# A change to a kernel

A Trainium2 kernel in Tile. Each change is traced through the code before it is run; then its result is given, and at the end why.

## The inputs

From the reference program:

~~~python
D_MODEL = 1024
BATCH = 1
SEQ = 256
DEPTH = 1
ATT_HEADS = 8
ATT_HEAD_DIM = 128
ATT_WIDTH = ATT_HEADS * ATT_HEAD_DIM
MOBA_BLOCK = 256
MOBA_TOPK = 3
Q_CHUNK = 128
ROPE_THETA = 500000.0
ROPE_DIM = ATT_HEAD_DIM // 4
GDN_HEADS = 8
GDN_KDIM = 128
GDN_VDIM = 128
GDN_KWIDTH = GDN_HEADS * GDN_KDIM
GDN_VWIDTH = GDN_HEADS * GDN_VDIM
CONV_WIDTH = 4
GDN_CHUNK = 64
EPS = 1e-6
NEG = -1e30
IN_SPLITS = [ATT_WIDTH, ATT_WIDTH, ATT_WIDTH, ATT_WIDTH,
             GDN_KWIDTH, GDN_KWIDTH, GDN_VWIDTH, GDN_VWIDTH,
             GDN_HEADS, GDN_HEADS,
             D_MODEL, D_MODEL]
IN_COLS = int(sum(IN_SPLITS))
IN_OFFSETS = [int(o) for o in np.cumsum(IN_SPLITS)[:-1]]
PLE_DIM = 256
MLA_HEADS = 8
MLA_NOPE_DIM = 64
MLA_ROPE_DIM = 32
MLA_V_DIM = 64
Q_LORA_RANK = 384
KV_LORA_RANK = 256
SB_HEADS = 8
SB_HEAD_DIM = 64
MLA_WIDTH = MLA_HEADS * MLA_V_DIM
SB_WIDTH = SB_HEADS * SB_HEAD_DIM
MIX_WIDTH = MLA_WIDTH + SB_WIDTH
ROPE_THETA_2 = 10000.0
Q_BLOCK = 128
def setup_inputs(seed=0):
    out = dict(first_inputs(seed))
    for name, value in second_inputs(seed + 1).items():
        if name != "x":
            out[name + "_2"] = value
    return out
def setup_inputs(seed=0):
    import zlib
    import numpy as np
    out = dict(_drawn_inputs(seed))
    spreads = {}
    factors = {'b_router_2': 2.797, 'b_gu_2': 8.0, 'b_dn_2': 8.0, 'g_ple_2': 22.497}
    for name, (base, spread) in spreads.items():
        noise = np.random.default_rng([zlib.crc32(name.encode()), seed]).standard_normal(out[name].shape)
        drawn = base * np.exp(spread * noise) if base else spread * noise
        out[name] = __import__('jax').numpy.asarray(drawn.astype(out[name].dtype))
    for name, factor in factors.items():
        out[name] = (out[name] * factor).astype(out[name].dtype)
    return out
~~~

## The kernel

This version passes the check below. Parts that the changes do not touch are left out, as marked.

~~~python
from contextlib import ExitStack
import concourse.bass as bass
import concourse.tile as tile
from concourse import mybir
from concourse._compat import with_exitstack
F32 = mybir.dt.float32
F32R = mybir.dt.float32r
I32 = mybir.dt.int32
U32 = mybir.dt.uint32
AF = mybir.ActivationFunctionType
ALU = mybir.AluOpType
AX = mybir.AxisListType
P = 128
S = 256
D = 1024
# ... lines 16 to 18 left out
def _consts():
# ... lines 20 to 34 left out
    for s in LEVELS:
        even = np.array([j for j in range(P) if (j // s) % 2 == 0])[None, :]
        lv.append((r // s == even // s + 1))
    cols["levels"] = np.concatenate(lv, 1)
    half = 16
    inv = np.power(np.float32(500000.0), -np.arange(half, dtype=np.float32) * np.float32(2.0 / 32))
# ... lines 41 to 46 left out
    off, at = {}, 0
# ... lines 48 to 54 left out
def tile_net(ctx: ExitStack, tc: tile.TileContext, a: dict, dbg=None):
    nc = tc.nc
    V, A, G, T, SY = nc.vector, nc.scalar, nc.gpsimd, nc.tensor, nc.sync
    dbg = dbg or {}
    cst = ctx.enter_context(tc.tile_pool(name="cst", bufs=1))
    st = ctx.enter_context(tc.tile_pool(name="st", bufs=1))
    sm = ctx.enter_context(tc.tile_pool(name="sm", bufs=4))
    hres = cst.tile([P, 2, D], F32, name="hres")
    xsrc = a["x"][0].rearrange("(t p) d -> p t d", p=P)
    SY.dma_start(hres[:, 0], xsrc[:, 0])
    cuts = [0, _COFF["iota"][0], _COFF["ones"][0], _CARR.shape[1]]
    ctab = [cst.tile([P, cuts[i + 1] - cuts[i]], F32, name=f"C{i}") for i in range(2)]
    SY.dma_start(ctab[0], a["const"][:, :cuts[1]])
    def cc(k):
        o, n = _COFF[k]
# ... lines 70 to 109 stand in the diff
            r_ = raw[i] if i < len(raw) else rows_piece(W, i)
            if i < wide:
                hi, lo = r_ if isinstance(r_, tuple) else piece(None, 4, 512, r_)
                pcs.append([(hi[:, k], lo[:, k]) for k in range(4)])
            else:
                pcs.append([])
                for q in range(2):
                    h_ = w.tile([P, 2, 512], F32R, name="w4")
                    l_ = w.tile([P, 2, 512], F32R, name="w4")
                    split(h_, l_, r_[:, q * 1024:(q + 1) * 1024].rearrange("p (k n) -> p k n", k=2))
                    pcs[-1] += [(h_[:, k], l_[:, k]) for k in range(2)]
        for t in range(2):
            ts = slice(t * P, (t + 1) * P)
            for nh in range(2):
                ps = pp.tile([P, 512], F32, name=name)
                for k in range(8):
                    hi, lo = pcs[2 * nh + k // 4][k % 4]
                    T.matmul(ps, xh[:, k, ts], hi, start=k == 0, stop=False)
                    T.matmul(ps, xh[:, k, ts], lo, start=False, stop=False)
                    T.matmul(ps, xl[:, k, ts], hi, start=False, stop=k == 7)
                evac(t, nh, ps)
    def proj_tok_g(pp, w, xh, xl, nk, n, evac, raw=None):
        ps = [pp.tile([P, 512], F32, name="pm") for _ in range(2)]
        step = min(nk, 2048 // n)
        for k0 in range(0, nk, step):
            kc = min(step, nk - k0)
            hi, lo = piece(w[k0 * P:(k0 + kc) * P], kc, n, raw and raw[k0 // step])
            for t in range(2):
                ts = slice(t * P, (t + 1) * P)
                for k in range(kc):
                    first, last = k0 + k == 0, k0 + k == nk - 1
                    T.matmul(ps[t][:, :n], xh[:, k0 + k, ts], hi[:, k], start=first, stop=False)
                    T.matmul(ps[t][:, :n], xh[:, k0 + k, ts], lo[:, k], start=False, stop=False)
                    T.matmul(ps[t][:, :n], xl[:, k0 + k, ts], hi[:, k], start=False, stop=last)
# ... lines 144 to 147 left out
    def proj_tok_first(pp, w, xh, xl, n, evac, between, raw=(None, None)):
        step = 2048 // n
        pcs = [piece(w[k0 * P:min(k0 + step, 8) * P], min(step, 8 - k0), n, raw[k0 // step]) for k0 in (0, step)]
        for t in range(2):
            ts = slice(t * P, (t + 1) * P)
            ps = pp.tile([P, 512], F32, name="pm")
            for k in range(8):
                hi, lo = (x_[:, k % step] for x_ in pcs[k // step])
                T.matmul(ps[:, :n], xh[:, k, ts], hi, start=k == 0, stop=False)
                T.matmul(ps[:, :n], xh[:, k, ts], lo, start=False, stop=False)
                T.matmul(ps[:, :n], xl[:, k, ts], hi, start=False, stop=k == 7)
# ... lines 159 to 161 left out
    def proj_T_g(pp, w, xh, xl, nk, evac, raw=None):
        ps = [pp.tile([P, 512], F32, name="pm") for _ in range(2)]
        for k0 in range(0, nk, 4):
            hi, lo = piece(w[k0 * P:(k0 + 4) * P], 4, 512, raw and raw[k0 // 4])
            for b in range(2):
                for j in range(2):
                    ns = slice((2 * b + j) * P, (2 * b + j + 1) * P)
                    o = ps[b][:, j * 256:(j + 1) * 256]
                    for k in range(4):
                        first = k0 + k == 0 and j == 0
                        last = k0 + k == nk - 1 and j == 1
                        T.matmul(o, hi[:, k, ns], xh[:, k0 + k], start=first, stop=False)
                        T.matmul(o, hi[:, k, ns], xl[:, k0 + k], start=False, stop=False)
                        T.matmul(o, lo[:, k, ns], xh[:, k0 + k], start=False, stop=last)
# ... lines 176 to 179 left out
    def drain(g):
        for _ in g:
# ... lines 182 to 186 left out
    def together(fill, gens, per=2.5):
        gens = list(gens)
        while True:
            alive = []
            for g in gens:
                for r in g:
                    alive.append(g)
                    break
            gens = alive
            t = 0.0
            while fill is not None and (t < per or not gens):
                r = next(fill, None)
                if r is None:
# ... lines 200 to 202 left out
                else:
                    gens.append(r)
            if fill is None and not gens:
                return
    class Pool:
        def __init__(self, pool, **bufs):
            self.pool, self.bufs = pool, bufs
        def tile(self, shape, dt, name):
            return self.pool.tile(shape, dt, name=name, bufs=self.bufs[name])
    class Pair:
        def __init__(self, w):
            self.t = [w.tile([P, 4, S], F32R, name="w4") for _ in range(2)]
        def __getitem__(self, key):
            _, c, sl = key if len(key) == 3 else (*key, slice(None))
            return self.t[c // 4][:, c % 4, sl]
        def part(self, c0, n, sl=slice(None)):
# ... lines 219 to 226 stand in the diff
        def part(self, c0, n, sl=slice(None)):
            return self.t[:, c0:c0 + n, sl]
    class View:
        def __init__(self, pair, c0):
            self.p, self.c0 = pair, c0
# ... lines 232 to 239 left out
    def transpose(out, in_):
        k = in_.shape[0]
        T.transpose(out, in_, ident[:k, :k])
# ... lines 243 to 246 left out
    def split(hi, lo, src, by=None):
        A.copy(hi, src)
        (by or V).tensor_tensor(lo, src, hi.bitcast(F32), ALU.subtract)
# ... lines 250 to 252 left out
    SY.dma_start(v0, a["pre_norm_w"].rearrange("o (c p) -> (o c) p", p=P))
    SY.dma_start(hres[:, 1], xsrc[:, 1])
# ... lines 255 to 258 left out
    def norm_T(wk, pm, x, gname, xh, xl, tiles=(0, 1)):
        us = {}
        for t in tiles:
            ss = sm.tile([P, 1], F32, name="n_ss")
            u = us[t] = wk.tile([P, D], F32, name="w4")
            A.activation(u, x[:, t], AF.Square, accum_out=ss)
            r = rsqrt(ss, 1, 1.0 / D, EPS, "n_r")
            V.tensor_scalar(u, x[:, t], r[:, :1], None, ALU.mult)
        for t in tiles:
            for b in range(2):
                ps = pm.tile([P, 4, P], F32, name="pm")
# ... lines 270 to 273 left out
                ts = slice(t * P, (t + 1) * P)
                split(xh.part(4 * b, 4, ts), xl.part(4 * b, 4, ts), uT)
    def softmax_T(wk, pm, heads, qT, kT, scale, normalise, res):
# ... lines 277 to 286 left out
                ps = pm.tile([P, per, kn], F32, name="pm")
# ... lines 288 to 301 left out
        PT = []
        dst = [wk.tile([P, 4, P], F32, name="w2") for _ in range(3)]
        for i, (pr, k0) in enumerate(((p0, 0), (p1, 0), (p1, P))):
            ps = pm.tile([P, 4, P], F32, name="pm")
# ... lines 306 to 318 left out
    keep = Pool(ctx.enter_context(tc.tile_pool(name="keep", bufs=1)), w4=4)
    ORDER = "01kstvo"
    cp = ctx.enter_context(ExitStack())
    pp = cp.enter_context(tc.tile_pool(name="pp", bufs=4, space=bass.MemoryType.PSUM))
    with ExitStack() as c1:
        wk = c1.enter_context(tc.tile_pool(name="wk", bufs=1))
        pm = c1.enter_context(tc.tile_pool(name="ps", bufs=4, space=bass.MemoryType.PSUM))
# ... lines 326 to 329 left out
        ps = pm.tile([P, P], F32, name="pm")
        transpose(ps[:, :8], v0)
        V.tensor_copy(vT[:, :8], ps[:, :8])
        xh = Pair(w)
        xl = Pair(w)
        norm_T(w, pm, x, "pre_norm_w", xh, xl)
        ctab.append(wk.tile([P, cuts[3] - cuts[2]], F32, name="C2"))
# ... lines 337 to 340 left out
        rows = [("conv_w", 96), ("gdn_norm_w", 1), ("g_cq_2", 3), ("g_ckv_2", 2),
                ("g_out_mla_2", 4), ("g_out_sb_2", 4), ("g_attn_2", 8), ("g_ple_2", 8)]
        vr = wk.tile([P, P], F32, name="vrow1")
        at = 0
        for n, k in rows:
            voff[n] = 8 + at
            src = a[n]
            src = src.rearrange("o t (c p) -> (o t c) p", p=P) if n == "conv_w" else src.rearrange("o (c p) -> (o c) p", p=P)
            SY.dma_start(vr[at:at + k], src)
            at += k
        ps = pm.tile([P, P], F32, name="pm")
# ... lines 352 to 396 left out
        def decays():
            hi, lo = piece(w_in[:, 8192:8208], 8, 16)
            ps = pp.tile([16, 256], F32, name="pm")
# ... lines 400 to 407 left out
            ps = pm.tile([P, 2, 16], F32, name="pm")
# ... lines 409 to 423 left out
            ps = pm.tile([P, 4, 8], F32, name="pm")
# ... lines 425 to 434 left out
        def conv_half(hh, res):
            for i in range(3):
                cv = w.tile([P, 4, S], F32, name="w4")
                def ev(b, ps, i=i, cv=cv):
# ... lines 439 to 460 left out
            ps = pm.tile([P, 4, P], F32, name="pm")
# ... lines 462 to 466 left out
        def gdn_half(hh, cq, ck, cv):
            hs = slice(hh * 4, hh * 4 + 4)
# ... lines 469 to 509 left out
                    ps = pm.tile([P, 2, 2, P], F32, name="pm")
# ... lines 511 to 526 left out
            for li, s in enumerate(LEVELS):
                ev = [Ts[t].rearrange("p h (b o s) -> p h b o s", o=2, s=s)[:, :, :, 0] for t in range(2)]
                ys, pss = [], []
                for t in range(2):
                    ps = pm.tile([P, 4, 64], F32, name="pm")
# ... lines 532 to 539 left out
                        ps = pm.tile([P, 4, 64], F32, name="pm")
# ... lines 541 to 545 left out
                    ps = pm.tile([P, 4, 64], F32, name="pm")
# ... lines 547 to 595 left out
        def attn_proj(hh, tok):
            for i, nm in enumerate("qkv"):
                z = w.tile([P, 2, 4, P], F32, name="w4")
                def ev(t, ps, z=z, nm=nm):
# ... lines 600 to 607 left out
        def attn_half(hh, tok):
# ... lines 609 to 618 left out
            PT, _ = res[0]
# ... lines 620 to 625 left out
            ps = pm.tile([P, 4, P], F32, name="pm")
# ... lines 627 to 631 left out
        def z_half(base, hh, res):
            sz = w.tile([P, 4, S], F32, name="w4")
            def ev(b, ps):
# ... lines 635 to 639 left out
        def gate_half(br, hh, res):
            gt = w.tile([P, 4, S], F32, name="w4")
            def ev(b, ps):
# ... lines 643 to 670 left out
        for br, (sz, wn) in enumerate(((sza, "w_branch_a"), (szb, "w_branch_b"))):
# ... lines 672 to 675 left out
            for hh in range(2):
                def ev(b, ps, br=br, hh=hh):
# ... lines 678 to 695 left out
        def ev(t, nh, ps):
# ... lines 697 to 709 left out
        xh = Pair(keep)
        xl = Pair(keep)
# ... lines 712 to 739 left out
                ps = pm.tile([P, 4, P], F32, name="pm")
# ... lines 741 to 746 left out
        def lora(g):
            def ev(t, ps):
# ... lines 749 to 763 left out
                    ps = pm.tile([P, 4, P], F32, name="pm")
# ... lines 765 to 772 left out
                ps = pm.tile([P, 4, 64], F32, name="pm")
# ... lines 774 to 781 left out
        def stick(g, qsT, ksT):
# ... lines 783 to 787 left out
            for par in range(2):
                rs = slice(64 * par, 64 * par + 64)
                hs = slice(2 * par, 2 * par + 2)
                z0 = pm.tile([P, 2, S], F32, name="pm")
                z1 = pm.tile([P, 2, P], F32, name="pm")
# ... lines 793 to 798 left out
                for z, sp, ls in ((z0, sp0[:, hs], ls0[:, hs]), (z1, sp1[:, hs], ls1[:, hs])):
# ... lines 800 to 802 left out
                    zz = w.tile([P, 2, S], F32, name="w2")[:, :, :z.shape[2]]
# ... lines 804 to 813 left out
                ps = pm.tile([P, 2, S], F32, name="pm")
# ... lines 815 to 819 left out
            ps = pm.tile([P, 4, P], F32, name="pm")
# ... lines 821 to 827 left out
            for t in range(2):
                ps = pm.tile([P, 4, 64], F32, name="pm")
                for j in range(4):
                    hs = slice((4 * g + j) * 64, (4 * g + j) * 64 + 64)
# ... lines 832 to 837 left out
        wo, pcs, acc, turned, ready, vs = [], [], [], [], [], []
        def out_T(src, t, c0_, gname):
# ... lines 840 to 846 left out
            ps = pm.tile([P, 4, P], F32, name="pm")
# ... lines 848 to 852 left out
            split(mh.part(c0_, 4, ts), ml.part(c0_, 4, ts), uT)
        def out_part(t, nh, hi, lo, c0_):
            ts = slice(t * P, (t + 1) * P)
            mh, ml = turned
            ps = acc[2 * t + nh]
            for k in range(4):
                T.matmul(ps, mh[:, c0_ + k, ts], hi[:, k], start=c0_ + k == 0, stop=False)
                T.matmul(ps, mh[:, c0_ + k, ts], lo[:, k], start=False, stop=False)
                T.matmul(ps, ml[:, c0_ + k, ts], hi[:, k], start=False, stop=c0_ + k == 7)
        def out_first():
            while len(ready) < 2:
                yield 0.0
            turned.extend(Pair(keep) for _ in range(2))
# ... lines 866 to 868 left out
            pcs.extend(piece(None, 4, 512, w_) for w_ in wo[:2])
            acc.extend(pp.tile([P, 512], F32, name="pm") for _ in range(4))
# ... lines 871 to 873 left out
        def fill2():
            proj_tok_first(pp, w_in2[:, 0:384], xh, xl, 384, lambda t, ps: A.copy(cq[:, t], ps),
                           lambda: norm_T(w, pm, hres, "g_attn_2", xh, xl, (1,)))
            yield latent(cq, 384, 0, "g_cq_2")
            yield from proj_tok_g(pp, w_in2[:, 384:672], xh, xl, 8, 288, lambda t, ps: A.copy(ckv[:, t], ps))
# ... lines 879 to 882 left out
            yield from proj_T_g(pp, w_in2[:, 672:1184], xh, xl, 8, lambda b, ps: A.activation(qsT[:, 2 * b:2 * b + 2], ps, AF.Copy, scale=SC))
            for c_ in ORDER:
                if c_ == "0":
                    yield from lora(0)
                    yield mla(0)
                elif c_ == "1":
                    yield from lora(1)
                    yield mla(1)
                elif c_ == "k":
                    yield from proj_T_g(pp, w_in2[:, 1184:1696], xh, xl, 8, lambda b, ps: A.copy(ksT[:, 2 * b:2 * b + 2], ps))
                elif c_ == "v":
                    v_ = w.tile([P, 2, 512], F32, name="w4")
                    yield from proj_tok_g(pp, w_in2[:, 1696:2208], xh, xl, 8, 512, lambda t, ps: A.copy(v_[:, t], ps))
                    vs.append(v_)
                elif c_ == "s":
                    yield stick(0, qsT, ksT)
# ... lines 899 to 904 stand in the diff
        for t in range(2):
# ... lines 906 to 918 stand in the diff
    wdn = a["w_dn_2"].rearrange("o e d f -> (o e d) f")
    EMB = 12
    def pieces(units):
# ... lines 922 to 942 stand in the diff
            if not r:
                r.append(nc.values_load(ap, engines=[mybir.EngineType.SP], min_val=0, max_val=NE - 1) * D)
            return r[0]
        return row
    with ExitStack() as c3:
        kp = c3.enter_context(tc.tile_pool(name="kp", bufs=1))
# ... lines 949 to 962 left out
        bguT = kp.tile([P, NE, 16], F32, name="bguT")
        lgs = [kp.tile([P, NE], F32, name="lg", bufs=2) for _ in range(2)]
        m8 = [kp.tile([P, 8], F32, name="m8", bufs=2) for _ in range(2)]
# ... lines 966 to 969 left out
        def place(i):
            col = lambda x, y: lambda t: (x if i < NS else y)[:, t, i:i + 1]
            bias = lambda: bguT[:, i]
            v = [col(vm_, vp)] + [lambda t: vo[:, t:t + 1]] * (i == DBL)
            return dict(v=v, g=col(gate, gp), bias=lambda: bguT[:, i],
                        row=(lambda: i * D) if i < NS else in_register(eidi[0:1, i:i + 1]))
        def unit(ps_, i):
            return dict(places=ps_, at=i)
        def kind(b):
            return "pair" if len(b["places"]) == 2 else "double" if len(b["places"][0]["v"]) == 2 else "single"
        def rows_of(b):
            return [(v, p["g"]) for p in b["places"] for v in p["v"]]
        with ExitStack() as c4:
            wk = c4.enter_context(tc.tile_pool(name="wk3", bufs=1))
            pm = c4.enter_context(tc.tile_pool(name="pm3", bufs=4, space=bass.MemoryType.PSUM))
            gmo = wk.tile([P, D], F32, name="gmo")
            SY.dma_start(gmo, a["g_moe_2"].broadcast_to([P, D]))
            brt = wk.tile([P, NE], F32, name="brt")
            SY.dma_start(brt, a["b_router_2"].broadcast_to([P, NE]))
            wr = wk.tile([P, 8, NE], F32, name="wr")
            SY.dma_start(wr, a["w_router_2"][0].rearrange("(k p) e -> p k e", p=P))
# ... lines 991 to 999 stand in the diff
                if len(units[-1]["places"]) == 1 and len(units) > 1 and DBL not in (i, i - 1):
                    units[-1]["places"].append(places[i])
# ... lines 1002 to 1008 stand in the diff
            ssq = sm.tile([P, 2, 2], F32, name="po_ss")
            def turn(t, b):
                hs = slice(b * 512, b * 512 + 512)
                V.tensor_tensor(us[t][:, hs], hres[:, t, hs], gmo[:, hs], ALU.mult)
                ps = pm.tile([P, 4, P], F32, name="pm")
                for j in range(4):
                    transpose(ps[:, j], us[t][:, (4 * b + j) * P:(4 * b + j + 1) * P])
                A.copy(uTs[t][:, 4 * b:4 * b + 4], ps)
                sq = wk.tile([P, 512], F32, name="sq")
                A.activation(sq, hres[:, t, hs], AF.Square, accum_out=ssq[:, t, b:b + 1])
                if b:
                    s1 = sm.tile([P, 1], F32, name="po_s1")
                    V.tensor_tensor(s1, ssq[:, t, 0:1], ssq[:, t, 1:2], ALU.add)
                    rr.append(rsqrt(s1, 1, 1.0 / D, EPS, "n_r"))
            def choose(t):
                lg = lgs[t]
                ps = pm.tile([P, NE], F32, name="pm")
# ... lines 1026 to 1029 left out
                f8 = wk.tile([P, 8], F32, name="f8", bufs=2)
                V.max(m8[t], lg)
                V.max_index(i8, m8[t], lg)
                V.tensor_copy(f8, i8)
# ... lines 1034 to 1046 stand in the diff
                    o = hres[:, t, nh * 512:nh * 512 + 512]
                    V.tensor_tensor(o, o, acc[2 * t + nh], ALU.add)
                    late.append((t, nh))
                    if len(late) > 1:
                        turn(*late.pop(0))
            turn(*late.pop(0))
            if "h2" in dbg:
                SY.dma_start(dbg["h2"].rearrange("(t p) d -> p t d", p=P), hres)
# ... lines 1055 to 1057 left out
            ps = pm.tile([P, 3, NE], F32, name="pm")
# ... lines 1059 to 1066 left out
            for t in range(2):
                ut.append(keep.tile([P, D], F32, name="w4"))
# ... lines 1069 to 1097 left out
        def changes():
# ... lines 1099 to 1111 left out
            x3 = wk.tile([P, NE, 16], F32, name="sw", bufs=4)
            V.tensor_tensor(x3, bguT, bc(o0, 16), ALU.mult)
            e = kp.tile([P, 16], F32, name="e16")
            V.tensor_reduce(e, x3.rearrange("p e c -> p c e"), AX.X, ALU.add)
            V.tensor_tensor(x3, bc(o0, 16), bm(bguT[:, DBL], NE), ALU.mult)
            V.tensor_tensor(bguT, bguT, bc(n0, 16), ALU.mult)
            V.tensor_tensor(bguT, bguT, x3, ALU.add)
            V.tensor_copy(bguT[:, DBL], e)
# ... lines 1120 to 1138 left out
        wk = c3.enter_context(tc.tile_pool(name="wk4", bufs=1))
        ph = c3.enter_context(tc.tile_pool(name="ph", bufs=4, space=bass.MemoryType.PSUM))
        pm = c3.enter_context(tc.tile_pool(name="pm4", bufs=4, space=bass.MemoryType.PSUM))
        def mm(*x_, **y_):
            return tc.keep_in_program_order(T.matmul(*x_, **y_))
        def turn_(out, in_):
            k = in_.shape[0]
            return tc.keep_in_program_order(T.transpose(out, in_, ident[:k, :k]))
        def gather(b):
            vs = [v for v, _ in rows_of(b)]
            nb = len(vs)
            dd = wk.tile([P, 2, 2, 64], F32, name="dd", bufs=2)
            for t in range(2):
                for i in range(nb):
                    V.tensor_scalar(dd[:, t, i], iota, vs[i](t), None, ALU.is_equal)
            b["xs"] = wk.tile([P, 8, P], F32, name="xs", bufs=2)
            n = nb * 64
            yield
# ... lines 1157 to 1163 stand in the diff
                yield
        def scatter_rows(b):
            dg = wk.tile([P, 2, 2, 64], F32, name="dg", bufs=1)
            rs = rows_of(b)
# ... lines 1168 to 1172 left out
            ps = pm.tile([P, 2, P], F32, name="pm")
            for t in range(2):
                turn_(ps[:, t], dg[:, t].rearrange("p a s -> p (a s)"))
# ... lines 1176 to 1180 left out
        def activation(b, z):
            kd = kind(b)
            n = 1 if kd == "single" else 2
            m = 8 // n
            if z < n:
                gl = []
# ... lines 1187 to 1194 stand in the diff
                            turn_(ps[:, c_], h)
                    gl.append(ps)
                for i in range(2):
                    ps = gl[i]
                    g = gl[i] = wk.tile([P, m, 64 * n], F32, name="sw", bufs=4)
                    cs = slice(i * 8 + z * m, i * 8 + z * m + m)
                    if kd == "pair":
                        bi = bguT[:, b["at"]:b["at"] + 2, cs].rearrange("p e c -> p c e")
                        bi = bi[:, :, :, None].broadcast_to([P, m, 2, 64])
                        V.tensor_tensor(g.rearrange("p c (e s) -> p c e s", e=2), ps.rearrange("p c (e s) -> p c e s", e=2), bi, ALU.add)
                    else:
                        V.tensor_tensor(g, ps, bc(b["places"][0]["bias"]()[:, cs], 64 * n), ALU.add)
# ... lines 1207 to 1215 left out
                b["act"].append(act)
                yield
        def gated(b, yp, room):
            b["y"] = yh, yl = [wk.tile([P, D], F32R, name=nm, bufs=nb) for nm, nb in (room or (("yh", 1), ("yl", 1)))]
            for n_ in range(2):
                ns = slice(n_ * 512, n_ * 512 + 512)
                A.activation(yh[:, ns], yp[n_], AF.Copy, scale=b["gs"])
                V.scalar_tensor_tensor(yl[:, ns], yp[n_], b["gs"], yh[:, ns].bitcast(F32), ALU.mult, ALU.subtract)
        def combine(b, tiles=(0, 1)):
            for t in tiles:
                pss = [pm.tile([P, 512], F32, name="pm") for _ in range(2)]
                for nh in range(2):
                    ns = slice(nh * 512, nh * 512 + 512)
                    for i, y in enumerate(b["y"]):
                        mm(pss[nh], b["oh"][:, t], y[:, ns], start=i == 0, stop=i == 1)
                for nh in range(2):
                    o = hres[:, t, nh * 512:nh * 512 + 512]
# ... lines 1233 to 1260 stand in the diff
                    sl = slice(j * 512, j * 512 + 512)
                    if kd == "double":
                        mm(o, x(None, chunk), ws[0][:, z, sl], start=chunk == 0, stop=chunk == nchunks - 1)
                        continue
                    for i in range(2):
                        if kd == "pair":
# ... lines 1267 to 1274 stand in the diff
            def start(g):
                next(g, None)
                todo.append(g)
# ... lines 1278 to 1281 left out
            def after(i):
                todo.extend(f(nxt) for f in more.get(i, ()))
# ... lines 1284 to 1287 left out
            for i in range(n + 1):
                if i < n:
                    b = units[i]
                    kd = kind(b)
# ... lines 1292 to 1303 stand in the diff
                        (V.tensor_copy if j // 2 else A.copy)(b["hs"][j // 2][:, j % 2 * 512:j % 2 * 512 + 512], hp[j])
                    for u_ in units[i + 2:i + 3] if i else units[1:3]:
                        start(gather(u_))
                    sc = scatter_rows(b)
                    next(sc)
                    todo += [activation(b, 0), sc, activation(b, 1)]
                if i:
                    b = units[i - 1]
                    kd = kind(b)
                    act = b["act"]
                    m = 8 // len(act)
                    half = lambda t_, c_: t_[:, c_ % m]
# ... lines 1316 to 1325 stand in the diff
                        done.append(b)
                    else:
                        todo.append(combine(b))
# ... lines 1329 to 1332 left out
        def load_biases(nxt):
            bdn.extend(wk.tile([P, 512], F32, name="bdn", bufs=2) for _ in range(2))
# ... lines 1335 to 1337 left out
        def biases(nxt):
            gT = wk.tile([P, 2, P], F32, name="gT")
            ps = pm.tile([P, 2, P], F32, name="pm")
            for t in range(2):
                turn_(ps[:NE, t], gate[:, t])
            V.tensor_copy(gT[:NE], ps[:NE])
            yield
            for nh in range(2):
                for t in range(2):
                    ns = slice(nh * 512, nh * 512 + 512)
                    ps = pm.tile([P, 512], F32, name="pm")
                    mm(ps, gT[:NE, t], bdn[nh][:NE], start=True, stop=True)
                    V.tensor_tensor(hres[:, t, ns], hres[:, t, ns], ps, ALU.add)
                    yield
        bdn, nov = [], []
        def blocks(nxt):
# ... lines 1354 to 1362 stand in the diff
                    cur = wk.tile([P, 2, 2], F32, name="cur")
                    oh = wk.tile([P, NE], F32, name="oh")
                    x1 = wk.tile([P, NE], F32, name="x1")
                    bs = wk.tile([P, 2], F32, name="bs")
                    jf = wk.tile([P, 1], F32, name="jf")
                    V.tensor_copy(jf, iota16[:, bass.ds(jv, 1)])
# ... lines 1369 to 1384 left out
                    ej = nc.values_load(ji[0:1, 1:2], engines=[mybir.EngineType.SP], min_val=0, max_val=NE - 1)
                    bi = bias_of(ej)
                    one = [unit([dict(row=lambda: ej * D, v=[lambda t: cur[:, 0, t:t + 1]],
# ... lines 1388 to 1395 stand in the diff
            nc.gpsimd.dma_start(emb[0], a["p_2"][0, 0].rearrange("(t p) d -> p t d", p=P))
            yield
        def embed(nxt):
            pt = emb[0]
            w_ = nxt()
# ... lines 1401 to 1407 stand in the diff
            pv.extend(keep.tile([P, D], F32, name="w4") for _ in range(2))
            for t in range(2):
                for nh in range(2):
                    ps = pm.tile([P, 512], F32, name="pm")
                    for k in range(2):
                        mm(ps, pT[:, k, t * P:(t + 1) * P], w_[:, k, nh * 512:nh * 512 + 512], start=k == 0, stop=k == 1)
                    A.copy(pv[t][:, nh * 512:nh * 512 + 512], ps)
                    yield
        first = [lambda nxt, g=g: g() for g in (chosen, gates, changes, overflow)]
        last = run(units, order, ready, {-1: first, 2: [load_biases], 3: [biases], 4: [blocks], 6: [load_embed], EMB - 1: [embed]})
# ... lines 1418 to 1432 stand in the diff
            s1 = sm.tile([P, 1], F32, name="po_s1")
            V.tensor_tensor(s1, ssq[:, t, 0:1], ssq[:, t, 1:2], ALU.add)
            return rsqrt(s1, 1, 1.0 / D, EPS, "n_r")
        for t in range(2):
            ts = slice(t * P, (t + 1) * P)
            drain(combine(last, (t,)))
            for b in range(2):
                ps = pm.tile([P, 4, P], F32, name="pm")
                for j in range(4):
                    transpose(ps[:, j], hres[:, t, (4 * b + j) * P:(4 * b + j + 1) * P])
                uT = wk.tile([P, 4, P], F32, name="sw", bufs=4)
                V.tensor_tensor(uT, ps, bc(vecs("g_ple_2", 4 * b, 4), P), ALU.mult)
                split(xh.part(4 * b, 4, ts), xl.part(4 * b, 4, ts), uT)
            for b in range(2):
                sg = wk.tile([P, 512], F32, name="sw", bufs=4)
# ... lines 1448 to 1454 stand in the diff
            ns = slice(nh * 512, nh * 512 + 512)
            o = hres[:, t, ns]
            sg = wk.tile([P, 512], F32, name="sw", bufs=4)
# ... lines 1458 to 1461 left out
            og[nh] = wk.tile([P, D], F32, name="hs", bufs=2)[:, :512]
# ... lines 1463 to 1466 left out
            for b in range(2):
# ... lines 1468 to 1472 left out
                SY.dma_start(a["out"][0, t * P:(t + 1) * P, b * 512:b * 512 + 512], o)
        proj_rows(ph, None, None, xh, xl, ev, gate_w, 4, "ph")
_INS = ["x", "pre_norm_w", "w_in", "conv_w", "a_log", "dt_bias", "gdn_norm_w", "w_branch_a", "w_branch_b", "w_out",
        "post_norm_w", "p_2", "positions_2", "w_in_2", "g_attn_2", "g_cq_2", "w_uq_2", "g_ckv_2", "w_ukv_2",
        "g_out_mla_2", "g_out_sb_2", "w_o_2", "g_moe_2", "w_router_2", "b_router_2", "w_gu_2", "b_gu_2", "w_dn_2",
        "b_dn_2", "g_ple_2", "w_ple_gate_2", "w_ple_proj_2", "g_final_2"]
def kernel(**inputs):
# ... lines 1480 to 1486 stand in the diff
        arrays[f"in_{name}_dram"] = v
        aps[name] = nc.dram_tensor(f"in_{name}_dram", v.shape, mybir.dt.from_np(v.dtype), kind="ExternalInput").ap()
    aps["out"] = nc.dram_tensor("out_0_dram", (1, S, D), F32, kind="ExternalOutput").ap()
# ... lines 1490 to 1493 left out
~~~

## The check

Each version is built for the chip and then run in the instruction-level simulator with its race detector on. The run must end, and the outputs must be finite and agree with the reference within bounds. A version can fail by a data race, a semaphore race, a deadlock, NaN or inf, wrong values, a read of memory that it has not written, or a refusal by the build. The simulator fills memory that was never written with NaN and refuses most reads of bytes that still belong to an earlier tile. Tile gives a tile its slot at its first write; tiles of one tag take their slots in the order in which the code first writes them, while other ready work may be reordered; a deadlock over slots is found when the kernel is built.

## Change 1, to the kernel above

~~~diff
--- before.py
+++ after.py
@@ -70,40 +70,29 @@
         i = max(i for i in range(3) if cuts[i] <= o)
         return ctab[i][:, o - cuts[i]:o - cuts[i] + n]
     ident = cc("ident")
-    RAW, HL = 3, 2
-    raws = [(st, "raw", RAW)]
-    parts = [(st, HL)]
-    count = [0, 0]
-    def slots():
-        return sum(n_ for _, _, n_ in raws)
-    def load(src, kc, n, pool=None, rows="(k p) n -> p k n"):
-        if pool is None:
-            i = count[0] % slots()
-            count[0] += 1
-            for pool, name, nb in raws:
-                if i < nb:
-                    break
-                i -= nb
-        else:
-            (pool, nb), name = pool, "raw"
-        raw = pool.tile([P, 2048], F32, name=name, bufs=nb)
-        SY.dma_start(raw[:, :kc * n].rearrange("p (k n) -> p k n", k=kc), src.rearrange(rows, p=P))
+    RAW, HL = 2, 2
+    half = [None]
+    def load(src, kc, n, raw=None):
+        if raw is None:
+            if half[0] is None:
+                t = st.tile([P, 2, 2048], F32, name="raw", bufs=RAW)
+                raw, half[0] = t[:, 0], t[:, 1]
+            else:
+                raw, half[0] = half[0], None
+        SY.dma_start(raw[:, :kc * n].rearrange("p (k n) -> p k n", k=kc), src.rearrange("(k p) n -> p k n", p=P))
         return raw
-    def piece(src, kc, n, raw=None, by=None):
+    def piece(src, kc, n, raw=None, room=None):
         if raw is None:
             raw = load(src, kc, n)
-        i = count[1] % sum(n_ for _, n_ in parts)
-        count[1] += 1
-        pool, nb = parts[0] if i < parts[0][1] else parts[1]
-        hi = pool.tile([P, 2048], F32R, name="whi", bufs=nb)
-        lo = pool.tile([P, 2048], F32R, name="wlo", bufs=nb)
+        pool, name, nb = room or (st, "hl", HL)
+        t = pool.tile([P, 2, 2048], F32R, name=name, bufs=nb)
         m = kc * n
-        split(hi[:, :m], lo[:, :m], raw[:, :m], by)
-        v = lambda t: t[:, :m].rearrange("p (k n) -> p k n", k=kc)
-        return v(hi), v(lo)
-    def rows_piece(W, i, pool=None):
+        split(t[:, 0, :m], t[:, 1, :m], raw[:, :m])
+        v = lambda t_: t_[:, :m].rearrange("p (k n) -> p k n", k=kc)
+        return v(t[:, 0]), v(t[:, 1])
+    def rows_piece(W, i, raw=None):
         nh, k0 = i // 2, (i % 2) * 4
-        return load(W[k0 * P:(k0 + 4) * P, nh * 512:(nh + 1) * 512], 4, 512, pool)
+        return load(W[k0 * P:(k0 + 4) * P, nh * 512:(nh + 1) * 512], 4, 512, raw)
     def proj_rows(pp, w, W, xh, xl, evac, raw=(), wide=2, name="pm"):
         pcs = []
         for i in range(4):
@@ -219,8 +208,7 @@
             assert c0 // 4 == (c0 + n - 1) // 4
             return self.t[c0 // 4][:, c0 % 4:c0 % 4 + n, sl]
     class Room:
-        def __init__(self):
-            t = st.tile([P, 2048], F32R, name="raw", bufs=RAW)
+        def __init__(self, t):
             self.t = t.rearrange("p (c s) -> p c s", c=8)
         def __getitem__(self, key):
             return self.t[key]
@@ -899,6 +887,7 @@
                 elif c_ == "t":
                     yield stick(1, qsT, ksT)
                 else:
+                    half[0] = None
                     wo.extend(rows_piece(a["w_o_2"][0], i) for i in (0, 2, 1, 3))
                     yield out_first()
         together(fill2(), [])
@@ -906,13 +895,16 @@
             out_T(osb, t, 4, "g_out_sb_2")
         for t in range(2):
             out_part(t, 1, *pcs[1], 0)
-        count[1] = 0
         rest = [piece(None, 4, 512, wo[2])]
-        count[0] = 0
     RAW2 = 4
     raw2 = ctx.enter_context(tc.tile_pool(name="raw2", bufs=1))
-    raws += [(raw2, "raw", RAW2), (raw2, "whi", 2), (raw2, "wlo", 2), (st, "whi", HL), (st, "wlo", HL)]
-    parts.append((raw2, 2))
+    early, later = (st, "raw", RAW), (raw2, "raw", RAW2)
+    rooms = [early] + [later] * RAW2 + [early] + [(st, "hl", HL)] * HL
+    count = [0]
+    def room(dt=F32):
+        pool, name, nb = rooms[count[0] % len(rooms)]
+        count[0] += 1
+        return pool.tile([P, 4096], dt, name=name, bufs=nb)
     NE = 32
     NJ = 15
     wgu = a["w_gu_2"].rearrange("o e d f -> (o e d) f")
@@ -922,21 +914,26 @@
         for i in range(len(units) + 1):
             if i < len(units):
                 rs = [p["row"]() for p in units[i]["places"]]
-                for k in range(8):
+                for k in range(4):
                     for r in rs:
-                        yield wgu[bass.ds(r + k * P, P)], 1, 2 * D, "(k p) n -> p k n"
+                        yield wgu[bass.ds(r + k * 2 * P, 2 * P)], 2, 2 * D
             if i:
                 rs = [p["row"]() for p in units[i - 1]["places"]]
-                for q in range(4):
+                for q in range(2):
                     for r in rs:
-                        yield wdn[bass.ds(r + q * 2 * P, 2 * P)], 2, D, "(p k) n -> p k n"
+                        yield wdn[bass.ds(r + q * 4 * P, 4 * P)], 4, D
             if i == EMB:
-                yield a["w_ple_proj_2"][0], 2, D, "(k p) n -> p k n"
-    def ahead_or_none(order):
-        for src, kc, m, rows in order:
-            return load(src, kc, m, None, rows), kc, m
-    def ahead(order, n, pool=None):
-        return [(load(src, kc, m, pool, rows), kc, m) for src, kc, m, rows in (next(order) for _ in range(n))]
+                yield a["w_ple_proj_2"][0], 2, D
+    def ahead(order, n):
+        r = []
+        for src, kc, m in order:
+            raw = room()
+            v = raw[:, :kc * m].rearrange("p (k n) -> p k n", k=kc)
+            SY.dma_start(v, src.rearrange("(p k) n -> p k n", p=P))
+            r.append(v)
+            if len(r) == n:
+                break
+        return r
     def in_register(ap):
         r = []
         def row():
@@ -991,9 +988,8 @@
             sums = wk.tile([P, 2, P], F32, name="sums")
             SY.dma_start(sums, a["const"][:, cuts[2]:cuts[2] + 2 * P].rearrange("p (a b) -> p a b", a=2))
             ones, ustr = sums[:, 0], sums[:, 1]
-            brs = [wk.tile([P, 2 * P], F32, name="br", bufs=2) for _ in range(2)]
-            for g in range(2):
-                SY.dma_start(brs[g], a["b_gu_2"][0].rearrange("e (q f) -> (e q) f", f=2 * P)[g * P:(g + 1) * P])
+            brs = wk.tile([P, 4 * P], F32, name="br")
+            SY.dma_start(brs, a["b_gu_2"][0].rearrange("e (q f) -> (e q) f", f=4 * P))
             places = [place(i) for i in range(NE)]
             units = [unit(places[:1], 0)]
             for i in range(1, NE):
@@ -1002,7 +998,7 @@
                 else:
                     units.append(unit([places[i]], i))
             order = pieces(units)
-            ready = ahead(order, RAW + RAW2 + 4)
+            ready = ahead(order, len(rooms) - HL)
             rr, ut = [], []
             us = [wk.tile([P, D], F32, name="u", bufs=2) for _ in range(2)]
             uTs = [wk.tile([P, 8, P], F32, name="uT", bufs=2) for _ in range(2)]
@@ -1034,13 +1030,13 @@
                 V.tensor_scalar(sel[:, t], iota32, f8[:, 0:1], None, ALU.is_equal)
                 for k in range(1, 4):
                     V.scalar_tensor_tensor(sel[:, t], iota32, f8[:, k:k + 1], sel[:, t], ALU.is_equal, ALU.add)
-            for g in range(2):
-                ps = pm.tile([P, 2, P], F32, name="pm")
-                for k in range(2):
-                    transpose(ps[:, k], brs[g][:, k::2])
-                A.copy(bguT[:, g * 16:(g + 1) * 16].rearrange("p e (q k) -> p k (e q)", k=2), ps)
+            ps = pm.tile([P, 4, P], F32, name="pm")
+            for k in range(4):
+                transpose(ps[:, k], brs[:, k::4])
+            A.copy(bguT.rearrange("p e (q k) -> p k (e q)", k=4), ps)
             late = []
             rest.append(piece(None, 4, 512, wo[3]))
+            ready += ahead(order, HL)
             for nh in range(2):
                 for t in range(2):
                     out_part(t, nh, *rest[nh], 4)
@@ -1157,7 +1153,8 @@
             for z in range(2):
                 ps = pm.tile([P, 4, P], F32, name="pm")
                 for c_ in range(4):
-                    ds_ = slice((4 * z + c_) * P, (4 * z + c_ + 1) * P)
+                    k, j = divmod(4 * z + c_, 2)
+                    ds_ = slice(k * 2 * P + j, (k + 1) * 2 * P, 2)
                     for t in range(2):
                         mm(ps[:, c_, :n], ut[t][:, ds_], dd[:, t, :nb], start=t == 0, stop=t == 1)
                 A.copy(b["xs"][:, 4 * z:4 * z + 4, :n], ps[:, :, :n])
@@ -1187,8 +1184,8 @@
                 for i in range(2):
                     ps = pm.tile([P, m, 64 * n], F32, name="pm")
                     for c_ in range(m):
-                        q, k = (z * m + c_) // 2, c_ % 2
-                        h = b["hs"][i][:, q * 2 * P + k:(q + 1) * 2 * P:2]
+                        q, k = divmod(z * m + c_, 4)
+                        h = b["hs"][i][:, q * 4 * P + k:(q + 1) * 4 * P:4]
                         if n == 1:
                             mm(ps[:, c_], h, cc("fold"), start=True, stop=True)
                         else:
@@ -1233,28 +1230,25 @@
                     V.tensor_tensor(o, o, pss[nh], ALU.add)
                 yield
         def bias_of(ev):
-            br = wk.tile([P, 512], F32, name="sw", bufs=4)[:8, :2 * P]
-            SY.dma_start(br, a["b_gu_2"][0].rearrange("e (q f) -> e q f", f=2 * P)[bass.ds(ev, 1)].rearrange("o q f -> (o q) f"))
-            ps = pm.tile([P, 2, 8], F32, name="pm")
-            for k in range(2):
-                turn_(ps[:, k], br[:, k::2])
+            br = wk.tile([P, 512], F32, name="sw", bufs=4)[:4]
+            SY.dma_start(br, a["b_gu_2"][0].rearrange("e (q f) -> e q f", f=4 * P)[bass.ds(ev, 1)].rearrange("o q f -> (o q) f"))
+            ps = pm.tile([P, 4, 4], F32, name="pm")
+            for k in range(4):
+                turn_(ps[:, k], br[:, k::4])
             bi = wk.tile([P, 16], F32, name="bie")
-            V.tensor_copy(bi.rearrange("p (q k) -> p k q", k=2), ps)
+            V.tensor_copy(bi.rearrange("p (q k) -> p k q", k=4), ps)
             return bi
         def run(units, order, ready, more=None, room=None):
             more = more or {}
             n = len(units)
             def refill():
-                while len(ready) < slots() - 1:
-                    r = ahead_or_none(order)
-                    if r is None:
-                        return
-                    ready.append(r)
+                n = len(rooms) - len(ready)
+                if n > 0:
+                    ready.extend(ahead(order, n))
             def nxt():
                 if not ready:
                     ready.extend(ahead(order, 1))
-                raw, kc, m = ready.pop(0)
-                return raw[:, :kc * m].rearrange("p (k n) -> p k n", k=kc)
+                return ready.pop(0)
             def products(kd, outs, chunk, x, ws, z, nchunks, js=(0, 1)):
                 for j in js:
                     o = outs[j]
@@ -1267,8 +1261,7 @@
                             c_, w_, zz = chunk, ws[i], z
                             first, last = c_ == 0, c_ == nchunks - 1
                         else:
-                            c_ = chunk + i
-                            w_, zz = (ws[i], z) if len(ws) == 2 else (ws[0], z + i)
+                            c_, w_, zz = chunk + i, ws[0], z + i
                             first, last = c_ < 2, c_ >= nchunks - 2
                         mm(o[64 * i:64 * i + 64], x(i, c_), w_[:, zz, sl], start=first, stop=last)
             todo = []
@@ -1292,12 +1285,12 @@
                     xs = b["xs"]
                     x = lambda h, c_: xs[:, c_] if h is None else xs[:, c_, 64 * h:64 * h + 64] if kd == "pair" else xs[:, c_, :64]
                     hp = [ph.tile([P, 512], F32, name="ph") for _ in range(4)]
-                    k = 0
-                    while k < 8:
-                        ws = [nxt() for _ in range(1 if kd == "double" else 2)]
-                        products(kd, hp, k, x, ws, 0, 8, range(4))
+                    step = 2 if kd == "single" else 1
+                    for k in range(4):
+                        ws = [nxt() for _ in b["places"]]
+                        for z in range(0, 2, step):
+                            products(kd, hp, 2 * k + z, x, ws, z, 8, range(4))
                         refill()
-                        k += 2 if kd == "single" else 1
                     b["act"] = []
                     b["hs"] = [wk.tile([P, D], F32, name="hs", bufs=2) for _ in range(2)]
                     for j in (0, 2, 1, 3):
@@ -1316,10 +1309,11 @@
                     x = lambda h, c_: (half(act[c_ // m], c_) if h is None else
                                        half(act[c_ // m], c_)[:, 64 * h:64 * h + 64] if kd == "pair" else half(act[c_ // m], c_))
                     yp = [pm.tile([P, 512], F32, name="pm") for _ in range(2)]
-                    for q in range(4):
+                    step = 2 if kd == "single" else 1
+                    for q in range(2):
                         ws = [nxt() for _ in b["places"]]
-                        for z in range(0, 2, 2 if kd == "single" else 1):
-                            products(kd, yp, 2 * q + z, x, ws, z, 8)
+                        for z in range(0, 4, step):
+                            products(kd, yp, 4 * q + z, x, ws, z, 8)
                         refill()
                     gated(b, yp, room)
                     if i == n:
@@ -1354,9 +1348,8 @@
             nov.append(nc.values_load(novi[0:1, 0:1], min_val=0, max_val=NJ))
             yield
         def further():
-            every = raws[:]
-            raws[:] = raws[:1]
-            count[0] = 0
+            every = rooms[:]
+            rooms[:] = [early] * RAW
             with tc.If(nov[0] > 0):
                 with tc.For_i(0, nov[0]) as jv:
                     ji = wk.tile([P, 2], I32, name="ji")
@@ -1388,8 +1381,7 @@
                                       g=lambda t: cur[:, 1, t:t + 1], bias=lambda: bi)], 0)]
                     for _ in combine(run(one, pieces(one), [], None, (("hs", 2), ("hs", 2)))):
                         pass
-            raws[:] = every
-        big = raw2, RAW2
+            rooms[:] = every
         pv, emb = [], []
         def load_embed(nxt):
             emb.append(wk.tile([P, 2, 256], F32, name="bdn", bufs=2))
@@ -1401,7 +1393,7 @@
             ps = pm.tile([P, 2, 2, P], F32, name="pm")
             for t in range(2):
                 for k in range(2):
-                    turn_(ps[:, k, t], pt[:, t, k * P:(k + 1) * P])
+                    turn_(ps[:, k, t], pt[:, t, k::2])
             pT = wk.tile([P, 2, S], F32, name="sw", bufs=4)
             V.tensor_copy(pT, ps.rearrange("p k t q -> p k (t q)"))
             yield
@@ -1418,15 +1410,16 @@
         if "h3" in dbg:
             SY.dma_start(dbg["h3"].rearrange("(t p) d -> p t d", p=P), hres)
             return
-        count[1] = 0
-        gate_w = [rows_piece(a["w_ple_gate_2"][0], i, big) for i in range(4)]
+        gate_w = []
+        for i in range(2):
+            t = raw2.tile([P, 2, 2048], F32, name="raw", bufs=RAW2)
+            gate_w += [rows_piece(a["w_ple_gate_2"][0], 2 * i + j, t[:, j]) for j in range(2)]
         gate_w[0] = piece(None, 4, 512, gate_w[0])
         further()
-        count[1] = 1
         gf = wk.tile([P, D], F32, name="xs", bufs=2)
         SY.dma_start(gf, a["g_final_2"][None, :].broadcast_to([P, D]))
-        xh = Room()
-        xl = Room()
+        t = st.tile([P, 2, 2048], F32R, name="raw", bufs=RAW)
+        xh, xl = Room(t[:, 0]), Room(t[:, 1])
         ssq = sm.tile([P, 2, 2], F32, name="po_ss")
         rr = []
         def total(t):
@@ -1448,7 +1441,7 @@
                 A.activation(sg, hres[:, t, b * 512:b * 512 + 512], AF.Square, accum_out=ssq[:, t, b:b + 1])
             rr.append(total(t))
             for i in ((1, 2), (3,))[t]:
-                gate_w[i] = piece(None, 4, 512, gate_w[i])
+                gate_w[i] = piece(None, 4, 512, gate_w[i], later if i > 1 else None)
         ssq = sm.tile([P, 2, 2], F32, name="po_ss")
         og = {}
         def ev(t, nh, ps):
@@ -1480,7 +1473,7 @@
     import numpy as np
     import concourse.bacc as bacc
     from concourse.bass_utils import run_bass_kernel_spmd
-    nc = bacc.Bacc("TRN2", target_bir_lowering=False, num_devices=1)
+    nc = bacc.Bacc("TRN2", target_bir_lowering=False, num_devices=1, dynamic_dma_scratch_size=4096)
     arrays, aps = {}, {}
     for name in _INS + ["const"]:
         v = np.ascontiguousarray(_CARR if name == "const" else inputs[name])
~~~

### Trace

1. The diff in order.
   - `load`: one `st` tag `raw`, two slots of [P,2,2048], handed out as halves through `half[0]`.
   - `piece`: hi and lo share a tile, tag `hl`, two slots. `rows_piece` takes a destination.
   - `Room`: takes a half tile.
   - `half[0] = None` before the `w_o_2` loads.
   - `rooms`: early, later×4, early, hl×2, with `room()` cycling over them.
   - `pieces`/`ahead`: 16 KiB loads, all "(p k)".
   - `brs`/`bguT`/`bias_of`: factor 4. `gather`: stride 2. `activation`: stride 4. `embed`: stride 2.
   - `refill`/`nxt`/`products`: new loops, no spare slot.
   - `further`, gate weights, final `Room`s.
   - `dynamic_dma_scratch_size=4096`.

2. Layout of gate/up. `wgu[bass.ds(r + k * 2 * P, 2 * P)]` with "(p k) n" puts row k·256+2p+z at partition p, plane z. Chunk 2k+z needs `xs[:, c]` to hold the same dimensions. `gather` takes `slice(k*2*P + j, (k+1)*2*P, 2)`: c=0 gives 0,2,..254; c=3 gives 257,259,..511; c=7 gives 769..1023. Each has 128 elements, matching the weight planes.

3. Layout of down. Row q·512+4p+k sits in plane k, chunk 4q+k. `activation` slices `hs` at q·512+k step 4, with `divmod(z*m+c_, 4)`. For pair m=4, z=1, c_=3: chunk 7, q=1, k=3, columns 515,519,..1023. Single has m=8 and covers chunks 0..7 in one pass. The planes agree.

4. Do the biases follow? `brs` has row e·4+Q and 512 columns, 128 rows in all. Transposing `brs[:, k::4]` gives partition p the value b[e, Q·512+4p+k], stored at column 4Q+k. `cs = i*8 + z*m` with Q=2i+q gives column 8i+4q+k, which is what step 3 needs. The view "p k (e q)" merges e (stride 16) with q (stride 4, count 4) evenly. `ps` is 4·128·4 = 2048 bytes, one bank. `bias_of` does the same with 4 rows: [4,128] turns to [128,4], `ident[:4,:4]`.

5. Embedding. `w_ple_proj_2` is 256 rows, row 2p+k; `pt[:, t, k::2]` gives partition p column 2p+k. These are consistent, and `w_[:, k, ...]` is inside [P,2,1024].

6. Product loops. Single: step 2, z=0, `c_ = 2k+i`, plane `z+i` 0..1; `first` at c_<2, `last` at c_≥6, so each half-partition group starts and stops once. Down: q=0,1 and z=0,2, chunks 0..7, planes up to 3. Pair: `ws[i]`, plane z, `first` at 0, `last` at 7. Double uses `ws[0][:, z, sl]` with one place and one load per k. The number of pops per unit (4 or 8 gate/up, 2 or 4 down) equals what `pieces` yields. A `for` left by `break` leaves the generator suspended, so no item is lost.

7. Early halves. Could loading a new tile wait on something not yet consumed? The first half of a tile reuses the tile whose two halves are loads i-4 and i-3; the old ring of three waited on load i-3. The second half adds no new slot wait. For consecutive loads the waits reach no younger load than before. The reset at "o" can skip one half, and then the waits reach i-2 and i-1. Those are loads of the preceding projection, whose `split`s are traced earlier and need no `w_o_2` byte, so no cycle is seen.

8. Does the prefetch overwrite `wo`? Loads (0,2) share tile A and (1,3) share tile B. The first `ahead` asks for six rooms: early (slot of A), four later, early (slot of B). B still holds `wo[3]`, read by `rest.append(piece(None, 4, 512, wo[3]))` further down. Tile releases a slot only after all accessors, so the DMA waits for that split. The split needs an `hl` slot, freed by `out_part(t, 1, *pcs[1], 0)`, which depends on no later load. It is ordered and has no cycle.

9. `ready += ahead(order, HL)` writes `hl` slots of `rest[0]` and `rest[1]`, whose readers `out_part(t, nh, *rest[nh], 4)` come later in the code. Those matmuls need `turned`, `acc` and `rest`, none of them from these DMAs. The order of `hl` first writes is rest[0], rest[1], then the two loads, so the wait ends.

10. Ring with no spare. Eight rooms match the slots: early 2, later 4, hl 2. Load k reuses the slot of load k-8, and `refill` runs after the products of the popped pieces, so readers precede it on the program-ordered PE. The exception is `embed`, which keeps `w_` over yields. If `w_` is item 0, item 8 takes its slot, if that is free by then. For a pair, pops per trip are two, so item 8 is first needed at the fourth trip, after six `products` calls. Formerly item 15 was needed at the eighth call, after seven. If the embed matmuls came after that point in PE order, `w_` would still be held and item 8 would need another slot of its tag. The pacing lines for `todo` are left out. Embed needs about five resumptions. That leaves little room if other generators stand in front, but nothing printed shows a cycle.

11. `further`: `rooms[:] = [early] * RAW`, ready empty. `nxt` loads one, the products consume it, `refill` loads two, and so on through 4+2 pieces in two slots; exhaustion returns an empty list. The inner `n` in `refill` is local and does not shadow the unit count.

12. Ending. Gate weights occupy two raw2 tiles, pieces 2 and 3 the other two, pieces 0 and 1 both `hl`. All four splits reach `proj_rows` as tuples, with `wide` 4. The two `Room`s are halves of one `st` raw tile, free after `further`; the `split`s write them before the matmuls read.

13. Space. Old: 24+32 KiB in `st`, 64 in `raw2`, 120. New: 32+32+64 = 128. `br` stays 2 KiB. That is +8 KiB, while the scratch drops from 16 KiB to 4 KiB, freeing 12. The full total cannot be formed, but the net is a decrease in every stage.

14. Is 4 KiB of descriptors enough? The Trainium skill says the carveout serves SWDGE rings and that too many descriptors on the Pool queue hang. The one printed Pool DMA, `emb[0]`, has 128·2 short runs, about 16 per engine per side plus one; at 16 bytes each that is 272 bytes per ring. The weights go through SY and use no such ring.

15. Weighing. No certain fault was found. The riskiest new access is the refill while `w_` is held, followed by the reduced scratch. The slot release over all accessors keeps data safe; only its pacing is unseen. The `wo[3]` reuse is closed by its `split`. The forecast is a pass.

Verdict before the run: it passes the check (chance of passing: 80 in 100).

### Result

The version passed the check. It also gave the right result on a Trainium2 chip.

## Why change 1 passed

A near version deadlocked:

~~~text
DeadlockException: Deadlock detected!
Tile raw_5434 (needed by I-5435, InstDMACopy from kernel.py::932) is waiting for a slot of tag 'raw' (without tag= or offset=, a tile's tag is its name) of pool 'st' (bufs=2); all of that tag's slots are held by raw_5169, raw_5424.
Tile hl_5451 (needed by I-5452, InstTensorCopy from kernel.py::236) is waiting for a slot of tag 'hl' (without tag= or offset=, a tile's tag is its name) of pool 'st' (bufs=2); all of that tag's slots are held by hl_5436, hl_5438.
[cut]
~~~

From that version to this one:

~~~diff
--- before.py
+++ after.py
@@ -999,5 +999,5 @@
                     units.append(unit([places[i]], i))
             order = pieces(units)
-            ready = ahead(order, len(rooms))
+            ready = ahead(order, len(rooms) - HL)
             rr, ut = [], []
             us = [wk.tile([P, D], F32, name="u", bufs=2) for _ in range(2)]
@@ -1037,4 +1037,5 @@
             late = []
             rest.append(piece(None, 4, 512, wo[3]))
+            ready += ahead(order, HL)
             for nh in range(2):
                 for t in range(2):
~~~

The weak place is the shared `hl` tag, which has two slots. `rooms` ends in `[(st, "hl", HL)] * HL`, so the last two prefetched weights use the slots that `rest.append(piece(None, 4, 512, wo[3]))` also needs.

The code and the Tile rule decide it: tiles of one tag are first written in code order. `ahead(order, len(rooms) - HL)` asks for six rooms and stops before `hl`. The split of `wo[3]` is then written, and only afterwards does `ready += ahead(order, HL)` claim both `hl` slots. Those two loads wait for the `out_part` readers of `rest`, and these need nothing from them.

The near version asked for all eight rooms first. Its message shows `hl_5451`, an InstTensorCopy (likely the split of `wo[3]`), waiting while `hl_5436` and `hl_5438` (likely the prefetched weights) hold the slots. Those are released only by expert products, which need the routing and so `rest[1]`. `raw_5434` (likely the second early room) waits on `raw_5169`, likely the tile with `wo[3]`, which that split must read.

The kernel before the change prefetched `RAW + RAW2 + 4`, or 11 of 15 ring entries. That left the four `whi` and `wlo` slots of `st` to `piece`.

The trace in hindsight. The forecast was right. Step 9 decided it, with step 8 covering the raw side: the `hl` order is rest[0], rest[1], then the two loads.

Step 7 is false in "the waits reach i-2 and i-1". After the reset skips a half, the new tile at load i takes the older slot, which holds loads i-3 and i-2. The tile with only i-1 is taken at load i+2. Step 11 is loose in "does not shadow the unit count": the inner `n` does shadow it inside `refill`, but it leaves the `n` of `run` unchanged, so nothing follows from it.

Step 10 rested on the left-out `todo` pacing, and step 13's total and step 14's list of Pool DMAs on unseen lines. The result settles that the embed ring does not deadlock and that the build fits. The right result on the chip shows that the smaller scratch served this run.

To carry over. When prefetch buffers borrow slots of a tag that earlier work still needs, list that tag's first writes in code order and check that every tile whose result leads to the prefetch's release is written before the prefetch takes the slots.
